# Two-layer transformer trunk with mixed self-attention, cross-attention and feed-forward blocks

A Trainium2 kernel in raw Bass, and a series of changes to it. Each change is traced through the code, then its result is given.

The sync queue streams weights from DRAM through four `raw` slots. ACT and DVE prepare a high and a low part of each weight tile, counted by `hi_ready` and `lo_ready`, and PE multiplies them into PSUM and counts `tile_used`. PE also transposes activations into PSUM banks, from which ACT's `heads` and DVE's `rests` write the high and low operand chunks, counted by `split_hi` and `split_lo`. Work such as operand preparation, norms and attention is written as generators whose `yield` steps are interleaved with the weight tiles of a group. Each engine runs its own program, and semaphore waits order the engines and the DMA queues.

## The inputs

The reference program's inputs, by name, type and shape:

~~~text
x: float32 [1, 256, 2048]
mem: float32 [1, 256, 2048]
mem_norm: float32 [2048]
mem_wkv: float32 [2048, 1024]
norms: float32 [2, 6, 2048]
xattn_wq: float32 [2, 2048, 512]
xattn_wo: float32 [2, 512, 2048]
ffn_w1: float32 [2, 2048, 8192]
ffn_w2: float32 [2, 8192, 2048]
ab_w_in: float32 [1, 2048, 6152]
ab_w_out: float32 [1, 2048, 2048]
fox_b_f: float32 [1, 8]
diff_lambda: float32 [1, 4, 128]
diff_subln: float32 [1, 256]
cd_w_in: float32 [1, 2048, 4160]
cd_w_out: float32 [1, 2048, 2048]
mla_q_norm: float32 [1, 512]
mla_kv_norm: float32 [1, 512]
mla_w_uq: float32 [1, 512, 1536]
mla_w_ukv: float32 [1, 512, 2048]
~~~

## The kernel

This version passes the check below. Parts that the changes do not touch are left out, as marked.

~~~python
from contextlib import ExitStack
import math
import numpy as np
import concourse.bass as bass
from concourse import mybir
F32 = mybir.dt.float32
F32R = mybir.dt.float32r
ALU = mybir.AluOpType
ACT = mybir.ActivationFunctionType
AX_X = mybir.AxisListType.X
P = 128
SEQ = 256
HALVES = SEQ // P
D = 2048
CH = D // P
FFN = 4 * D
BLOCKS = FFN // 1024
EPS = 1e-6
HD = 128
FOX_W = 1024
DIFF_HEADS = 4
MLA_ROPE = 64
MLA_QK = HD + MLA_ROPE
MEM_LEN = 256
XW = 512
SCALE = HD ** -0.5
MLA_SCALE = MLA_QK ** -0.5
LAM_INIT = 0.8 - 0.6 * math.exp(0.0)
MASKED = -1e36
RAW = 4
RING = 4
TILE = 1024
LEAD = 3
C_ID, C_TRI, C_ONE, C_DIST, C_MASK, C_COS, C_SIN, C_END = np.cumsum([0, 128, 128, 128, 384, 384, 64, 64]).tolist()
GROUPS = [
# ... lines 36 to 48 left out
OUT_GROUPS = ("abo0", "abo1", "cdo0", "cdo1", "xo00", "xo01", "xo10", "xo11")
FFN_GROUPS = 3 * BLOCKS
FFN_TILES = BLOCKS * (16 + 2 * 8)
def col_banks(width):
    n = -(-width // 512)
    return [(c * (width // n), width // n) for c in range(n)]
# ... lines 55 to 72 left out
PLAN = plan_groups()
SPLITS = running([("mem", 8), ("a0", 8), ("o0a", 4), ("o0b", 4), ("x0", 8), ("xo0", 2), ("f0", 8), ("h0", 4 * BLOCKS),
                  ("a1", 8), ("c1", 4), ("o1a", 4), ("o1b", 4), ("x1", 8), ("xo1", 2), ("f1", 8), ("h1", 4 * BLOCKS)])
TURN_BANKS = [("gain", 1), ("mem_k", 2), ("cum", 1), ("fq", 4), ("fk", 4), ("dq", 4), ("dk", 4), ("xq0", 2),
              ("kpe", 1), ("mq", 4), ("kn0", 2), ("kn1", 2), ("qn", 4), ("qpe", 2), ("mk", 4), ("xq1", 2)]
TURNS = running(TURN_BANKS)
def turned_by(name):
    return int(dict(TURN_BANKS)[name] > 1), 1
TURNED_ACT = running([(n, turned_by(n)[0]) for n, _ in TURN_BANKS])
TURNED_DVE = running([(n, turned_by(n)[1]) for n, _ in TURN_BANKS])
UNITS = running([("fox", 8), ("diff", 8), ("x0", 4), ("mla", 8), ("moba", 8), ("x1", 4)])
NORMS = running([(n, 1) for n in ("mem", "a0", "sub", "pa0", "x0", "px0", "f0", "pf0",
                                  "a1", "c1", "pa1", "x1", "px1", "f1", "pf1")])
SQUARES = running([(n, 1) for n in ("mem", "a0", "sub", "x0", "f0", "a1", "c1", "x1", "f1")])
GAIN_COL = {"mem": 0, "a0": 16, "x0": 32, "f0": 48, "a1": 64, "x1": 80, "f1": 96, "q": 112, "kv": 116}
POST = {"pa0": (0, 1), "px0": (0, 3), "pf0": (0, 5), "pa1": (1, 1), "px1": (1, 3), "pf1": (1, 5)}
POST_AT = {n: i for i, n in enumerate(POST)}
BEFORE = {"x0": "pa0", "f0": "px0", "a1": "pf0", "x1": "pa1", "f1": "px1"}
SMALL_LOADS, GAIN_LOADS = 3, 9
FOX_FIRST, MLA_FIRST = 5, 2
NEXT_GROUP = {"mem": "mem", "x0": "xq0", "f0": "ffn0", "a1": "cqkv", "x1": "xq1", "f1": "ffn1"}
PIECES = 4
PREFILL = 3
def at(i, per, static):
    return static if i is None else i * per + static
class Mlp:
    TILES, SPLITS, ACT, DVE = 64, 8, 2, 10
    def __init__(self, l):
        g = PLAN[f"ffn{l}"]
        self.l, self.g, self.t, self.a, self.v, self.s = l, g["index"], g["tile"], g["act"], g["dve"], SPLITS[f"h{l}"]
    def up(self, b):
        return (self.g + b, self.t + 16 * b) if b < 2 else (self.g + 3 * b - 2, self.t + 32 * b - 16)
    def down(self, b, half):
        if b == 0:
            return self.g + 2 + half, self.t + 32 + 8 * half
        if b == BLOCKS - 1:
            return self.g + 3 * b + 1 + half, self.t + 32 * b + 16 + 8 * half
        return self.g + 3 * b + 2 + half, self.t + 32 * b + 32 + 8 * half
    def hid_dve(self, b):
        return self.v + (0 if b == 0 else 5 * b - 4)
    def y_dve(self, b, half):
        return self.v + (5 * b + 2 if b < BLOCKS - 1 else 5 * b + 1) + 2 * half
def trunk(nc, x, mem, mem_norm, mem_wkv, norms, xattn_wq, xattn_wo, ffn_w1, ffn_w2, ab_w_in, ab_w_out,
          fox_b_f, diff_lambda, diff_subln, cd_w_in, cd_w_out, mla_q_norm, mla_kv_norm, mla_w_uq, mla_w_ukv,
          consts, out):
    AB, CD = ab_w_in[0], cd_w_in[0]
    weights = {
# ... lines 120 to 129 left out
    with ExitStack() as ctx:
        def sb(name, shape, dt=F32, own=ctx):
            return own.enter_context(nc.sbuf_tensor(name, shape, dt))
        def sem(name):
            return ctx.enter_context(nc.semaphore(name))
        PS = ctx.enter_context(nc.psum_tensor("PS", [P, 8, 512], F32))
# ... lines 136 to 141 left out
        w_lo = sb("w_lo", [P, RING, TILE], F32R)
        const = sb("const", [P, C_END])
        mem_kT = sb("mem_kT", [P, 4, MEM_LEN])
        mem_v = sb("mem_v", [P, HALVES, XW])
        gain_rows = sb("gain_rows", [120, P])
        gain_col = sb("gain_col", [P, 120])
        small = sb("small", [P, 192])
# ... lines 149 to 169 left out
        sb("mixer_region", [P, 6 * 8 * SEQ + 2 * 1024 + 5 * SEQ])
        ident = const[:, C_ID:C_TRI]
        tri = const[:, C_TRI:C_ONE]
        ones = const[:, C_ONE:C_DIST]
        dist = const[:, C_DIST:C_MASK]
        mask = const[:, C_MASK:C_COS]
        cos = const[:, C_COS:C_SIN].rearrange("p (t r) -> p t r", t=2)
        sin = const[:, C_SIN:C_END].rearrange("p (t r) -> p t r", t=2)
        b_f = small[:, 0:8]
        gate_z = small[:, 8:24].rearrange("p (t h) -> p t h", t=2)
# ... lines 180 to 190 left out
        rstd_pre = small[:, 152:154]
        rstd_post = small[:, 154:156]
        rstd_c = small[:, 156:160]
        sumsq_post = small[:, 160:164]
        post_base = small[:, 164:166]
        sumsq_pre = small[:, 166:168]
        sumsq_c = small[:, 168:172]
        newton = small[:, 128:136]
        seed = small[:, 136:144]
        lam_rows = prob[:, 0, :]
        cumT = prob[0:8, 1, 0:SEQ]
        key_cum = v_b[:, :, :].rearrange("p t (h k) -> p (t h) k", k=SEQ)
        x_loaded, const_loaded, small_loaded, gain_rows_loaded = map(sem, ("x_loaded", "const_loaded", "small_loaded", "gain_rows_loaded"))
        mem_loaded = [sem(f"mem_loaded{p}") for p in range(PIECES)]
        raw_loaded = [sem(f"raw_loaded{s}") for s in range(RAW)]
        gain_loaded = sem("gain_loaded")
        hi_ready, lo_ready, tile_used = map(sem, ("hi_ready", "lo_ready", "tile_used"))
        evac_act, evac_dve = sem("evac_act"), sem("evac_dve")
        turn_done, turned_act, turned_dve = map(sem, ("turn_done", "turned_act", "turned_dve"))
        xturn_done, split_hi, split_lo = map(sem, ("xturn_done", "split_hi", "split_lo"))
        squares_act, var_ready, seed_ready, rstd_ready = map(
            sem, ("squares_act", "var_ready", "seed_ready", "rstd_ready"))
        resid_ready = sem("resid_ready")
        s_done, soft_ready, p_ready, pt_done, pt_ready, o_done, o_ready = map(
            sem, ("s_done", "soft_ready", "p_ready", "pt_done", "pt_ready", "o_done", "o_ready"))
        act_chain, dve_chain = sem("act_chain"), sem("dve_chain")
        gate_pe, gate_act, gate_dve = map(sem, ("gate_pe", "gate_act", "gate_dve"))
        key_cum_act, relu_act, relu_dve, lam_exp = map(sem, ("key_cum_act", "relu_act", "relu_dve", "lam_exp"))
        sub_scaled, rope_ready, lam_ready, out_stored = map(sem, ("sub_scaled", "rope_ready", "lam_ready", "out_stored"))
        y_zero, y_squares, y_gained = map(sem, ("y_zero", "y_squares", "y_gained"))
        def bank(index, c, t):
            return 4 * (index % 2) + 2 * t + c
        def side_of(name):
            return 4 * ((PLAN[name]["index"] + 1) % 2)
        def finished(eng, name):
            eng.wait_ge(tile_used, PLAN[name]["tile"] + PLAN[name]["tiles"])
        def evacuated(eng, name):
            g = PLAN[name]
            eng.wait_ge(evac_act, g["act"] + g["evacs"])
            eng.wait_ge(evac_dve, g["dve"] + g["evacs"])
        def turns_evacuated(eng, name):
            eng.wait_ge(turned_act, TURNED_ACT[name] + turned_by(name)[0])
            eng.wait_ge(turned_dve, TURNED_DVE[name] + turned_by(name)[1])
        def split(eng, name, banks):
            eng.wait_ge(split_hi, SPLITS[name] + banks)
            eng.wait_ge(split_lo, SPLITS[name] + banks)
        def sums(index, t, width):
            first, parts = bank(index, 0, t), col_banks(width)
            if len(parts) == 1:
                return PS[:, first, 0:width]
            return PS[:, first:first + 2, 0:parts[0][1]]
        def like(to, width):
            n = len(col_banks(width))
            return to if n == 1 else to.rearrange("p (c w) -> p c w", c=n)
        def operand_bank(name, pair):
            return 4 * ((PLAN[NEXT_GROUP[name]]["index"] + 1) % 2) + pair % 4
        def chained(*sides):
            for side in sides:
                yield from side
        def wait_then(wait, side):
            wait()
            yield from side
# ... lines 253 to 280 left out
                    self.qpe, self.kpe = qpeT[r:r + 64, j // 2, :], kpeT[r:r + 64, :]
                self.exp_scale = 1.0 if family == "fox" else self.scale
                self.dv = 2 * HD if family == "diff" else HD
                self.parts = [(0, 0, P), (1, P, 2 * P)] if self.causal else [(0, 0, 2 * P), (1, 2 * P, 2 * P)]
                self.cols = sum(p[2] for p in self.parts)
        def units(family, a=0, b=8):
            return [Unit(family, n) for n in range(a, b)]
        block = ctx.enter_context(nc.Block())
        @block.sync
        def _(sp):
            def piece(of, p):
                return of[:, :, p * D // PIECES:(p + 1) * D // PIECES]
            sp.dma_start(const[:, :], consts).then_inc(const_loaded, 16)
            for p in range(PIECES):
                sp.dma_start(piece(rows, p), piece(mem[0].rearrange("(t p) d -> p t d", p=P), p)).then_inc(mem_loaded[p], 16)
            def load(i, dma, source, per, width):
                slot = dma % RAW
                if i is not None or dma >= RAW:
                    sp.wait_ge(hi_ready, at(i, Mlp.TILES, 2 * dma - 2 * RAW + 2))
                    sp.wait_ge(lo_ready, at(i, Mlp.TILES, 2 * dma - 2 * RAW + 2))
                sp.dma_start(raw[:, slot, 0:2 * per * width].rearrange("p (c w) -> p c w", w=width), source)\
                    .then_inc(raw_loaded[slot], 16)
            def load_group(name):
                g = PLAN[name]
                w, col = weights[name]
                height = 2 * g["per"] * P
                for n in range(g["tiles"] // 2):
                    if name == "mem" and n == RAW:
                        sp.dma_start(resid[:, :, :], x[0].rearrange("(t p) d -> p t d", p=P)).then_inc(x_loaded, 16)
                    source = w[n * height:(n + 1) * height, col:col + g["width"]].rearrange("(c p) w -> p c w", p=P)
                    load(None, g["tile"] // 2 + n, source, g["per"], g["width"])
            def load_up(l, i, b, tile):
                for n in range(8):
                    source = ffn_w1[l][2 * n * P:2 * (n + 1) * P, bass.ds(at(i, 2048, b * 1024), 1024)]
                    load(i, tile // 2 + n, source.rearrange("(c p) w -> p c w", p=P), 1, 1024)
            def load_down(l, i, b, tile):
                for half in range(2):
                    for n in range(4):
                        source = ffn_w2[l][bass.ds(at(i, 2048, b * 1024 + 2 * n * P), 2 * P), 1024 * half:1024 * (half + 1)]
                        load(i, tile // 2 + 4 * half + n, source.rearrange("(c p) w -> p c w", p=P), 1, 1024)
            for name, chunks, _, _ in GROUPS:
                if chunks is not None:
                    load_group(name)
                    continue
                l = int(name[3])
                m = Mlp(l)
                load_up(l, None, 0, m.up(0)[1])
                load_up(l, None, 1, m.up(1)[1])
                load_down(l, None, 0, m.down(0, 0)[1])
                with sp.Fori(0, (BLOCKS - 2) // 2) as i:
                    for b in (1, 2):
                        load_up(l, i, b + 1, m.up(b + 1)[1])
                        load_down(l, i, b, m.down(b, 0)[1])
                load_down(l, None, BLOCKS - 1, m.down(BLOCKS - 1, 0)[1])
            for p in range(PIECES):
                sp.wait_ge(resid_ready, 2 * PIECES * POST_AT["pf1"] + 2 * p + 2)
                sp.dma_start(piece(out[0].rearrange("(t p) d -> p t d", p=P), p), piece(resid, p)).then_inc(out_stored, 16)
            sp.wait_ge(out_stored, 16 * PIECES)
        @block.gpsimd
        def _(pool):
            for to, source in ((b_f, fox_b_f[0:1, :].to_broadcast([P, 8])),
                               (subln[:, :], diff_subln[0:1, :].to_broadcast([P, 2 * HD])),
                               (lam_rows, diff_lambda.rearrange("a b d -> a (b d)").to_broadcast([P, 4 * HD]))):
                pool.dma_start(to, source).then_inc(small_loaded, 16)
            for name, (l, i) in POST.items():
                if name[1] == "a":
                    pool.wait_ge(o_done, UNITS["diff" if l == 0 else "moba"] + 8)
                else:
                    pool.wait_ge(resid_ready, 2 * PIECES * POST_AT[name])
                pool.dma_start(gain_row[:, :], norms[l, i:i + 1, :].to_broadcast([P, D])).then_inc(gain_loaded, 16)
        @block.scalar
        def _(act):
            chain = [0]
            def link(ins):
                chain[0] += 1
                ins.then_inc(act_chain, 1)
                act.wait_ge(act_chain, chain[0])
# ... lines 358 to 369 left out
            def stream_group(name, side=iter(()), first=0, count=None, done=0):
                g = PLAN[name]
                stream(None, g["tile"] + first, count or g["tiles"], g["per"] * g["width"], side, done)
            def prefill(name, first=0):
                if name.startswith("ffn"):
                    stream(None, PLAN[name]["tile"], PREFILL, TILE)
                else:
                    stream_group(name, first=first, count=PREFILL)
            def evacuate(name, to, scale=None):
                g = PLAN[name]
                finished(act, name)
                nc.scalar.activation(like(to, g["width"]), sums(g["index"], 0, g["width"]), ACT.Copy,
                                     scale=rstd_pre[:, 0:1] if scale is None else scale).then_inc(evac_act, 1)
            def turned(name, to, side):
                n = dict(TURN_BANKS)[name] // 2
                act.wait_ge(turn_done, TURNS[name] + n)
                nc.scalar.activation(to[:, 0:2 * n, :].rearrange("p (b c) s -> p b (c s)", c=2), PS[:, side:side + n, :], ACT.Copy)\
                    .then_inc(turned_act, 1)
            def heads(name, pair, b, to=x_hi, gain=None):
                act.wait_ge(xturn_done, SPLITS[name] + pair + 1)
                c = 2 * pair
                if gain is None:
                    nc.scalar.activation(to[:, c:c + 2, :].rearrange("p c s -> p (c s)"), PS[:, b, :], ACT.Copy).then_inc(split_hi, 1)
                    return
                nc.scalar.activation(to[:, c, :], PS[:, b, 0:SEQ], ACT.Copy, scale=gain_col[:, gain + c:gain + c + 1])
                nc.scalar.activation(to[:, c + 1, :], PS[:, b, SEQ:2 * SEQ], ACT.Copy,
                                     scale=gain_col[:, gain + c + 1:gain + c + 2]).then_inc(split_hi, 1)
            def rstd_seed(name, width=2):
                act.wait_ge(var_ready, NORMS[name] + 1)
                link(nc.scalar.activation(newton[:, 0:width], var[:, 0:width], ACT.Ln))
                nc.scalar.activation(seed[:, 0:width], newton[:, 0:width], ACT.Exp, scale=-0.5).then_inc(seed_ready, 1)
            def row_squares(source, scratch):
                for t in range(HALVES):
                    ins = nc.scalar.activation(scratch(t), source[:, t, :], ACT.Square, accum_out=sumsq_pre[:, t:t + 1])
                ins.then_inc(squares_act, 1)
            def side_operand(name):
                for pair in range(4, 8):
                    heads(name, pair, operand_bank(name, pair), gain=GAIN_COL[name])
                    yield
                row_squares(resid, lambda t: rows[:, t, :])
# ... lines 410 to 412 left out
                act.wait_ge(rstd_ready, NORMS[name] + 1)
            def handover(name):
                for pair in range(4):
                    heads(name, pair, operand_bank(name, pair), gain=GAIN_COL[name])
            def attend(us, side):
                for s in range(len(us) + 2):
                    if 1 <= s <= len(us):
                        a = us[s - 1]
                        act.wait_ge(pt_done, a.u + 1)
                        if a.u >= 2:
                            act.wait_ge(o_done, a.u - 1)
                        nc.scalar.activation(prob[:, a.u % 2, 0:a.cols], PS[:, side + 2, 0:a.cols], ACT.Copy).then_inc(pt_ready, 1)
                    if s < len(us):
                        a = us[s]
                        act.wait_ge(soft_ready, a.u + 1)
# ... lines 428 to 456 left out
            def mixer_out(names, last_proj, family, o_names, sub, norm, following):
# ... lines 458 to 461 left out
                for pair in range(4):
                    heads(o_names[0], pair, side + pair)
                stream_group(first, attend(units(family), side), 0, 8, PREFILL)
                prefill(first, 8)
# ... lines 466 to 472 left out
                for pair in range(4):
                    heads(o_names[1], pair, side + pair, x_hi[:, 8:16, :])
                stream_group(first, first=8, count=8, done=PREFILL)
                out_projection(names, norm, following)
            def cross(l):
                handover(f"x{l}")
                stream_group(f"xq{l}", side_operand(f"x{l}"), done=PREFILL)
                prefill(f"xo{l}0")
# ... lines 481 to 484 left out
                for pair in range(2):
                    heads(f"xo{l}", pair, pair)
                stream_group(f"xo{l}0", done=PREFILL)
                out_projection((f"xo{l}0", f"xo{l}1"), f"px{l}", f"ffn{l}")
            def mlp(l, following):
# ... lines 490 to 506 left out
                def y_row_squares(half):
                    for t in range(HALVES):
                        act.wait_ge(evac_dve, m.y_dve(BLOCKS - 1, half) + t + 1)
                        ins = nc.scalar.activation(x_hi[:, 4 * t:4 * t + 4, :].rearrange("p c s -> p (c s)"),
                                                   y_acc[:, t, 1024 * half:1024 * (half + 1)], ACT.Square,
                                                   accum_out=sumsq_post[:, 2 * half + t:2 * half + t + 1])
                    ins.then_inc(y_squares, 1)
# ... lines 514 to 518 left out
                def up(i, b, side=iter(()), done=0):
                    stream(i, m.up(b)[1], 16, 1024, side, done)
                def down(i, b, half, side=iter(())):
                    stream(i, m.down(b, half)[1], 8, 1024, side)
                handover(f"f{l}")
                up(None, 0, side_operand(f"f{l}"), PREFILL)
                up(None, 1, hidden(None, 0))
                down(None, 0, 0, hidden(None, 1))
                down(None, 0, 1)
                with act.Fori(0, (BLOCKS - 2) // 2) as i:
                    for b in (1, 2):
                        up(i, b + 1)
                        down(i, b, 0, hidden(i, b + 1))
                        down(i, b, 1)
                down(None, BLOCKS - 1, 0)
                down(None, BLOCKS - 1, 1, side_last())
                if following:
                    prefill(following)
                y_row_squares(1)
                rstd_seed(f"pf{l}")
            gain_loads = [(gain_rows[0:16, :], mem_norm)]
            for n, (l, i) in enumerate([(0, 0), (0, 2), (0, 4), (1, 0), (1, 2), (1, 4)]):
                gain_loads.append((gain_rows[16 + 16 * n:32 + 16 * n, :], norms[l, i]))
            gain_loads += [(gain_rows[112:116, :], mla_q_norm[0]), (gain_rows[116:120, :], mla_kv_norm[0])]
            assert len(gain_loads) == GAIN_LOADS
            for to, source in gain_loads:
                act.dma_start(to, source.rearrange("(c p) -> c p", p=P)).then_inc(gain_rows_loaded, 16)
            act.wait_ge(turned_dve, TURNED_DVE["gain"] + 1)
            handover("mem")
            prefill("mem")
            def side_first():
                for pair in range(4, 8):
                    heads("mem", pair, operand_bank("mem", pair), gain=GAIN_COL["mem"])
                    yield
                for p in range(PIECES):
                    act.wait_ge(mem_loaded[p], 16)
                row_squares(rows, lambda t: (qT_a, kT_a)[t][:, :, :].rearrange("p h s -> p (h s)"))
                act.wait_ge(lam_ready, 1)
                nc.scalar.activation(lam[:, 2:4], lam[:, 0:2], ACT.Exp).then_inc(lam_exp, 1)
                yield
                rstd_seed("mem")
                for pair in range(8):
                    act.wait_ge(tile_used, 2 * pair + 2)
                    heads("a0", pair, operand_bank("mem", pair), gain=GAIN_COL["a0"])
                    yield
                act.wait_ge(rstd_ready, NORMS["mem"] + 1)
            stream_group("mem", side_first(), done=PREFILL)
            def side_memory():
                g = PLAN["mem"]
                finished(act, "mem")
                nc.scalar.activation(qT_b[:, 0:2, :].rearrange("p h s -> p (h s)"), PS[:, bank(g["index"], 0, 0), :], ACT.Copy,
                                     scale=rstd_pre[:, 0:1])
                nc.scalar.activation(mem_v[:, 0, :], PS[:, bank(g["index"], 1, 0), :], ACT.Copy, scale=rstd_pre[:, 0:1])\
                    .then_inc(evac_act, 1)
# ... lines 573 to 582 left out
            def side_value(name, to):
                evacuate(name, to[:, 0, :])
                yield
# ... lines 586 to 614 left out
            mlp(0, "cqkv")
            handover("a1")
            stream_group("cqkv", side_operand("a1"), done=PREFILL)
            def side_latent():
                evacuate("cqkv", rows[:, 0, 0:1024])
                yield
            stream_group("kpe", side_latent())
            def side_low_rank():
# ... lines 623 to 634 left out
                for pair in range(4):
                    heads("c1", pair, side_of("mq") + pair, c_hi, GAIN_COL["q"])
                    yield
                act.wait_ge(rstd_ready, NORMS["c1"] + 1)
            stream_group("mq", side_low_rank())
            stream_group("uq0", side_turn("mq", qT_b, "uq0"))
            def side_query(name, first):
                evacuate(name, rows[:, 0, first:first + 768], rstd_c[:, 0:1])
                yield
# ... lines 644 to 674 left out
        def _(dve):
            chain = [0]
            def link(ins):
                chain[0] += 1
                ins.then_inc(dve_chain, 1)
                dve.wait_ge(dve_chain, chain[0])
# ... lines 681 to 689 left out
            def stream_group(name, side=iter(()), first=0, count=None, done=0):
                g = PLAN[name]
                stream(None, g["tile"] + first, count or g["tiles"], g["per"] * g["width"], side, done)
            def prefill(name, first=0):
                if name.startswith("ffn"):
                    stream(None, PLAN[name]["tile"], PREFILL, TILE)
                else:
                    stream_group(name, first=first, count=PREFILL)
            def evacuate(name, to, scale=None):
                g = PLAN[name]
                finished(dve, name)
                nc.vector.tensor_scalar(like(to, g["width"]), sums(g["index"], 1, g["width"]),
                                        rstd_pre[:, 1:2] if scale is None else scale, None, ALU.mult).then_inc(evac_dve, 1)
            def turned(name, to, side):
# ... lines 704 to 706 left out
                nc.vector.tensor_copy(to[:, 2 * n:2 * banks, :].rearrange("p (b c) s -> p b (c s)", c=2), PS[:, side + n:side + banks, :])\
                    .then_inc(turned_dve, 1)
            def rests(name, pair, b, hi=x_hi, lo=x_lo, gain=None):
                dve.wait_ge(split_hi, SPLITS[name] + pair + 1)
                c = 2 * pair
                if gain is None:
                    nc.vector.tensor_tensor(lo[:, c:c + 2, :].rearrange("p c s -> p (c s)"), PS[:, b, :],
                                            hi[:, c:c + 2, :].rearrange("p c s -> p (c s)").bitcast(F32), ALU.subtract)\
                        .then_inc(split_lo, 1)
                    return
                nc.vector.scalar_tensor_tensor(out=lo[:, c, :], in0=PS[:, b, 0:SEQ], scalar=gain_col[:, gain + c:gain + c + 1],
                                               in1=hi[:, c, :].bitcast(F32), op0=ALU.mult, op1=ALU.subtract)
                nc.vector.scalar_tensor_tensor(out=lo[:, c + 1, :], in0=PS[:, b, SEQ:2 * SEQ],
                                               scalar=gain_col[:, gain + c + 1:gain + c + 2],
                                               in1=hi[:, c + 1, :].bitcast(F32), op0=ALU.mult, op1=ALU.subtract)\
                    .then_inc(split_lo, 1)
            def squares(scratch, source, to):
                return nc.vector.tensor_tensor_reduce(scratch, source, source, 1.0, 0.0, ALU.mult, ALU.add, to)
# ... lines 725 to 732 left out
            def row_rstd(name, width, length, source, to):
                dve.wait_ge(squares_act, SQUARES[name] + 1)
                nc.vector.tensor_scalar(var[:, 0:width], source, 1.0 / length, EPS, ALU.mult, ALU.add).then_inc(var_ready, 1)
                refine(name, width, to)
            def post_rstd(name):
                nc.vector.scalar_tensor_tensor(out=var[:, 0:2], in0=sumsq_post[:, 2:4], scalar=1.0 / D, in1=post_base[:, :],
                                               op0=ALU.mult, op1=ALU.add).then_inc(var_ready, 1)
                refine(name, 2, rstd_post[:, :])
            def post_first():
                link(nc.vector.tensor_scalar(post_base[:, :], sumsq_post[:, 0:2], 1.0 / D, EPS, ALU.mult, ALU.add))
# ... lines 743 to 749 left out
            def side_operand(name):
# ... lines 751 to 755 left out
                yield
            def handover(name):
                update((0, 1))
                for pair in range(4):
                    rests(name, pair, operand_bank(name, pair), gain=GAIN_COL[name])
                update((2, 3))
            def attend(us, side):
                for s in range(len(us) + 2):
                    if s < len(us):
                        a = us[s]
                        S, L = PS[:, side + a.u % 2, 0:a.cols], logit[:, a.u % 2, 0:a.cols]
# ... lines 767 to 785 left out
                    if s >= 2:
# ... lines 787 to 793 left out
                        for t in range(HALVES):
                            O = PS[:, side + 3, t * a.dv:(t + 1) * a.dv]
# ... lines 796 to 850 left out
            def cross(l):
                handover(f"x{l}")
                stream_group(f"xq{l}", side_operand(f"x{l}"), done=PREFILL)
                prefill(f"xo{l}0")
# ... lines 855 to 862 left out
            def mlp(l, following):
# ... lines 864 to 904 left out
                def up(i, b, side=iter(()), done=0):
                    stream(i, m.up(b)[1], 16, 1024, side, done)
                def down(i, b, half, side=iter(())):
                    stream(i, m.down(b, half)[1], 8, 1024, side)
                def zero_sums():
# ... lines 910 to 912 left out
                    dve.wait_ge(y_zero, HALVES * (l + 1))
                handover(f"f{l}")
                up(None, 0, chained(side_operand(f"f{l}"), zero_sums()), PREFILL)
                up(None, 1, hidden(None, 0))
# ... lines 917 to 924 left out
                down(None, BLOCKS - 1, 1, side_last())
                if following:
                    prefill(following)
                for _ in accumulate(None, BLOCKS - 1, 1):
                    pass
                gained_sums(1)
                dve.wait_ge(y_squares, 2 * l + 2)
                dve.wait_ge(y_gained, 4 * l + 4)
                post_rstd(f"pf{l}")
            dve.wait_ge(turn_done, TURNS["gain"] + 1)
            nc.vector.tensor_copy(gain_col[:, :], PS[:, 0, 0:120]).then_inc(turned_dve, 1)
            dve.wait_ge(turned_dve, TURNED_DVE["gain"] + 1)
            for pair in range(4):
                rests("mem", pair, operand_bank("mem", pair), gain=GAIN_COL["mem"])
            prefill("mem")
            def side_first():
                for pair in range(4, 8):
                    rests("mem", pair, operand_bank("mem", pair), gain=GAIN_COL["mem"])
                    if pair == 6:
                        dve.wait_ge(small_loaded, 16 * SMALL_LOADS)
                        for n in range(2):
                            ins = nc.vector.tensor_tensor_reduce(logit[:, 0, n * HD:(n + 1) * HD], lam_rows[:, 2 * n * HD:(2 * n + 1) * HD],
                                                                 lam_rows[:, (2 * n + 1) * HD:(2 * n + 2) * HD], 1.0, 0.0, ALU.mult,
                                                                 ALU.add, lam[:, n:n + 1])
                        ins.then_inc(lam_ready, 1)
                        nc.vector.tensor_scalar(subln[:, :], subln[:, :], 1.0 - LAM_INIT, None, ALU.mult)
                    yield
                yield
                row_rstd("mem", 2, D, sumsq_pre[:, :], rstd_pre[:, :])
                dve.wait_ge(lam_exp, 1)
                link(nc.vector.tensor_tensor(lam[:, 4:5], lam[:, 3:4], lam[:, 2:3], ALU.subtract))
                link(nc.vector.tensor_scalar(lam[:, 4:5], lam[:, 4:5], -LAM_INIT, None, ALU.add))
                for pair in range(8):
                    rests("a0", pair, operand_bank("mem", pair), gain=GAIN_COL["a0"])
                    yield
            stream_group("mem", side_first(), done=PREFILL)
            def side_memory():
                g = PLAN["mem"]
                finished(dve, "mem")
                nc.vector.tensor_scalar(qT_b[:, 2:4, :].rearrange("p h s -> p (h s)"), PS[:, bank(g["index"], 0, 1), :],
                                        rstd_pre[:, 1:2], None, ALU.mult)
                nc.vector.tensor_scalar(mem_v[:, 1, :], PS[:, bank(g["index"], 1, 1), :], rstd_pre[:, 1:2], None, ALU.mult)\
                    .then_inc(evac_dve, 1)
                yield
                yield
# ... lines 970 to 975 left out
            def side_value(name, to):
                evacuate(name, to[:, 1, :])
                yield
# ... lines 979 to 1018 left out
            mlp(0, "cqkv")
            handover("a1")
            stream_group("cqkv", side_operand("a1"), done=PREFILL)
            def side_latent():
                evacuate("cqkv", rows[:, 1, 0:1024])
                yield
            stream_group("kpe", side_latent())
            def rotate(source, to, t, heads, done):
                c = cos[:, t:t + 1, :].to_broadcast([P, heads, 32])
                s = sin[:, t:t + 1, :].to_broadcast([P, heads, 32])
                t1, t2 = source[:, :, 0:32], source[:, :, 32:64]
                a = logit[:, 0, 0:32 * heads].rearrange("p (h r) -> p h r", h=heads)
                b = logit[:, 1, 0:32 * heads].rearrange("p (h r) -> p h r", h=heads)
                nc.vector.tensor_tensor(a, t1, c, ALU.mult)
                link(nc.vector.tensor_tensor(b, t2, s, ALU.mult))
# ... lines 1034 to 1062 left out
            def side_query(name, first):
                evacuate(name, rows[:, 1, first:first + 768], rstd_c[:, 2:3])
                yield
# ... lines 1066 to 1103 left out
        def _(pe):
# ... lines 1105 to 1124 left out
            def stream_group(name, side=iter(()), operand=None, first=0, count=None, hi=x_hi, lo=x_lo):
                g = PLAN[name]
                products(None, g["tile"] + first, count or g["tiles"], g["index"], g["per"], g["width"], g["chunks"],
                         hi, lo, operand, first * g["per"], side)
            def operand_of(name, base=0):
                def operand(ch):
                    if ch % 2 == 0 and ch >= base:
                        split(pe, name, (ch - base) // 2 + 1)
# ... lines 1133 to 1138 left out
            def turn(name, source, side):
                for b in range(dict(TURN_BANKS)[name]):
                    turn_bank(side + b, source, (2 * b, 2 * b + 1)).then_inc(turn_done, 1)
            def row_chunk(first, step=P):
                return lambda j, t: rows[:, t, first + j * step:first + j * step + P]
            def turn_pair(name, pair, source):
                turn_bank(operand_bank(name, pair), source, (2 * pair, 2 * pair + 1)).then_inc(xturn_done, 1)
            def resid_chunk(j, t):
                return resid[:, t, j * P:(j + 1) * P]
            def updated(name, pair):
                pe.wait_ge(resid_ready, 2 * PIECES * POST_AT[BEFORE[name]] + 2 * (pair // 2) + 2)
            def handover(name):
                for pair in range(4):
                    updated(name, pair)
                    turn_pair(name, pair, resid_chunk)
# ... lines 1154 to 1159 left out
            def attend(us, side):
                for s in range(len(us) + 2):
                    if s < len(us):
# ... lines 1163 to 1165 left out
                        for t, col, keys in a.parts:
                            S = PS[:, side + a.u % 2, col:col + keys]
# ... lines 1168 to 1172 left out
                    if 1 <= s <= len(us):
# ... lines 1174 to 1177 left out
                        for col in range(0, a.cols, P):
                            mm = nc.tensor.transpose(PS[:, side + 2, col:col + P], logit[:, a.u % 2, col:col + P], ident)
                        mm.then_inc(pt_done, 1)
                    if s >= 2:
# ... lines 1182 to 1198 left out
            def mixer_out(names, last_proj, first_family, family, o_names, sub):
# ... lines 1200 to 1205 left out
                def attend_after_split():
                    split(pe, o_names[0], 4)
                    yield from attend(units(family), side)
                stream_group(first, attend_after_split(), operand_of(o_names[0]), 0, 8)
# ... lines 1210 to 1217 left out
            def cross(l):
                handover(f"x{l}")
                evacuated(pe, "abo0" if l == 0 else "cdo0")
                stream_group(f"xq{l}", side_operand(f"x{l}"), operand_of(f"x{l}"))
# ... lines 1222 to 1231 left out
            def mlp(l):
# ... lines 1233 to 1240 left out
                def up(i, b, side=iter(()), operand=None):
                    g, tile = m.up(b)
                    products(i, tile, 16, g, 1, 1024, CH, x_hi, x_lo, operand, 0, side)
                def down(i, b, half, side=iter(())):
                    g, tile = m.down(b, half)
                    products(i, tile, 8, g, 1, 1024, 8, h_hi[b % 2], h_lo[b % 2], None, 0, side)
                def sums_free(i, b, half):
                    pe.wait_ge(evac_dve, at(i, Mlp.DVE, m.y_dve(b, half) + 2))
                def hidden_split(i, b):
                    pe.wait_ge(split_hi, at(i, Mlp.SPLITS, m.s + 4 * b + 4))
                    pe.wait_ge(split_lo, at(i, Mlp.SPLITS, m.s + 4 * b + 4))
                handover(f"f{l}")
                evacuated(pe, f"xo{l}0")
                up(None, 0, side_operand(f"f{l}"), operand_of(f"f{l}"))
# ... lines 1255 to 1259 left out
                with pe.Fori(0, (BLOCKS - 2) // 2) as i:
                    for b in (1, 2):
                        sums_free(i, b - 1, 0)
                        up(i, b + 1)
                        sums_free(i, b - 1, 1)
                        down(i, b, 0, hidden(i, b + 1))
                        hidden_split(i, b + 1)
                        down(i, b, 1)
                sums_free(None, BLOCKS - 2, 0)
                down(None, BLOCKS - 1, 0)
                sums_free(None, BLOCKS - 2, 1)
                down(None, BLOCKS - 1, 1)
            pe.wait_ge(const_loaded, 16)
            pe.wait_ge(gain_rows_loaded, 16 * GAIN_LOADS)
            nc.tensor.transpose(PS[:, 0, 0:120], gain_rows[:, :], ident[0:120, 0:120]).then_inc(turn_done, 1)
            def mem_pair(pair):
                pe.wait_ge(mem_loaded[pair // 2], 16)
                turn_pair("mem", pair, row_chunk(0))
            for pair in range(4):
                mem_pair(pair)
            def side_first():
                for pair in range(4, 8):
                    split(pe, "mem", pair - 3)
                    mem_pair(pair)
                    yield
                yield
                pe.wait_ge(x_loaded, 16)
                for pair in range(8):
                    if pair < 4:
                        split(pe, "mem", pair + 5)
                    else:
                        split(pe, "a0", pair - 3)
                    turn_pair("mem", pair, resid_chunk)
                    yield
            pe.wait_ge(turned_dve, TURNED_DVE["gain"] + 1)
            stream_group("mem", side_first(), operand_of("mem"))
            split(pe, "a0", 8)
            def side_memory():
                yield
                evacuated(pe, "mem")
# ... lines 1300 to 1306 left out
            def side_gate():
# ... lines 1308 to 1317 left out
                for t in range(HALVES):
                    mm = nc.tensor.transpose(PS[0:8, side + 3, t * P:(t + 1) * P], cum[:, t, :], ident)
                mm.then_inc(turn_done, 1)
                yield
                turns_evacuated(pe, "cum")
                for h in range(8):
                    mm = nc.tensor.matmul(PS[:, side + h // 2, (h % 2) * SEQ:(h % 2 + 1) * SEQ],
                                          ident[0:8, h:h + 1].to_broadcast([8, P]), cumT, start=True, stop=True)
                mm.then_inc(gate_pe, 1)
                yield
# ... lines 1328 to 1341 left out
            mlp(0)
            handover("a1")
            pe.wait_ge(evac_dve, Mlp(0).y_dve(BLOCKS - 1, 0) + 2)
            stream_group("cqkv", side_operand("a1"), operand_of("a1"))
# ... lines 1346 to 1348 left out
            def side_low_rank():
# ... lines 1350 to 1352 left out
                for t in range(HALVES):
                    mm = nc.tensor.transpose(PS[:, side_of("mq"), t * P:(t + 1) * P], rows[:, t, 1088:1216], ident)
                mm.then_inc(turn_done, 1)
                yield
# ... lines 1357 to 1361 left out
            stream_group("mq", side_low_rank())
            split(pe, "c1", 4)
            stream_group("uq0", side_turn("mq", "uq0"), hi=c_hi, lo=c_lo)
            turns_evacuated(pe, "mq")
# ... lines 1366 to 1411 left out
_INS = ["x", "mem", "mem_norm", "mem_wkv", "norms", "xattn_wq", "xattn_wo", "ffn_w1", "ffn_w2", "ab_w_in", "ab_w_out",
        "fox_b_f", "diff_lambda", "diff_subln", "cd_w_in", "cd_w_out", "mla_q_norm", "mla_kv_norm", "mla_w_uq", "mla_w_ukv"]
def kernel(**inputs):
# ... lines 1415 to 1419 left out
    for name in _INS + ["consts"]:
        a = np.ascontiguousarray(inputs[name]) if name != "consts" else shape_constants()
        arrays[f"in_{name}_dram"] = a
        args.append(nc.dram_tensor(f"in_{name}_dram", a.shape, _mybir.dt.from_np(a.dtype), kind="ExternalInput").ap())
    args.append(nc.dram_tensor("out_0_dram", (1, SEQ, D), F32, kind="ExternalOutput").ap())
# ... lines 1425 to 1428 left out
~~~

## The check

Each version is built for the chip and then run in the instruction-level simulator with its race detector on. The run must end, and the outputs must be finite and agree with the reference within bounds. A version can fail by a data race (a PSUM bank conflict among them), a semaphore race, a deadlock, NaN or inf, wrong values, a read of memory that it has not written, or a refusal by the build. The simulator fills memory that was never written with NaN and refuses most reads of bytes that still belong to an earlier tile.

## Change 1, to the kernel above

~~~diff
--- before.py
+++ after.py
@@ -88,7 +88,7 @@
 POST = {"pa0": (0, 1), "px0": (0, 3), "pf0": (0, 5), "pa1": (1, 1), "px1": (1, 3), "pf1": (1, 5)}
 POST_AT = {n: i for i, n in enumerate(POST)}
 BEFORE = {"x0": "pa0", "f0": "px0", "a1": "pf0", "x1": "pa1", "f1": "px1"}
-SMALL_LOADS, GAIN_LOADS = 3, 9
+SMALL_LOADS, GAIN_LOADS = 3, 4
 FOX_FIRST, MLA_FIRST = 5, 2
 NEXT_GROUP = {"mem": "mem", "x0": "xq0", "f0": "ffn0", "a1": "cqkv", "x1": "xq1", "f1": "ffn1"}
 PIECES = 4
@@ -200,7 +200,7 @@
         lam_rows = prob[:, 0, :]
         cumT = prob[0:8, 1, 0:SEQ]
         key_cum = v_b[:, :, :].rearrange("p t (h k) -> p (t h) k", k=SEQ)
-        x_loaded, const_loaded, small_loaded, gain_rows_loaded = map(sem, ("x_loaded", "const_loaded", "small_loaded", "gain_rows_loaded"))
+        x_loaded, ident_loaded, const_loaded, small_loaded, gain_rows_loaded = map(sem, ("x_loaded", "ident_loaded", "const_loaded", "small_loaded", "gain_rows_loaded"))
         mem_loaded = [sem(f"mem_loaded{p}") for p in range(PIECES)]
         raw_loaded = [sem(f"raw_loaded{s}") for s in range(RAW)]
         gain_loaded = sem("gain_loaded")
@@ -290,9 +290,17 @@
         def _(sp):
             def piece(of, p):
                 return of[:, :, p * D // PIECES:(p + 1) * D // PIECES]
-            sp.dma_start(const[:, :], consts).then_inc(const_loaded, 16)
-            for p in range(PIECES):
+            def load_mem(p):
                 sp.dma_start(piece(rows, p), piece(mem[0].rearrange("(t p) d -> p t d", p=P), p)).then_inc(mem_loaded[p], 16)
+            sp.dma_start(ident, consts[:, C_ID:C_TRI]).then_inc(ident_loaded, 16)
+            prenorms = norms.rearrange("l (i two) (c p) -> (l i) two c p", two=2, p=P)[:, 0]
+            gain_loads = [(gain_rows[0:16, :], mem_norm.rearrange("(c p) -> c p", p=P)),
+                          (gain_rows[16:112, :], prenorms),
+                          (gain_rows[112:116, :], mla_q_norm[0].rearrange("(c p) -> c p", p=P)),
+                          (gain_rows[116:120, :], mla_kv_norm[0].rearrange("(c p) -> c p", p=P))]
+            for to, source in gain_loads:
+                sp.dma_start(to, source).then_inc(gain_rows_loaded, 16)
+            load_mem(0)
             def load(i, dma, source, per, width):
                 slot = dma % RAW
                 if i is not None or dma >= RAW:
@@ -305,7 +313,10 @@
                 w, col = weights[name]
                 height = 2 * g["per"] * P
                 for n in range(g["tiles"] // 2):
+                    if name == "mem" and 1 <= n < PIECES:
+                        load_mem(n)
                     if name == "mem" and n == RAW:
+                        sp.dma_start(const[:, C_TRI:C_END], consts[:, C_TRI:C_END]).then_inc(const_loaded, 16)
                         sp.dma_start(resid[:, :, :], x[0].rearrange("(t p) d -> p t d", p=P)).then_inc(x_loaded, 16)
                     source = w[n * height:(n + 1) * height, col:col + g["width"]].rearrange("(c p) w -> p c w", p=P)
                     load(None, g["tile"] // 2 + n, source, g["per"], g["width"])
@@ -338,6 +349,7 @@
             sp.wait_ge(out_stored, 16 * PIECES)
         @block.gpsimd
         def _(pool):
+            pool.wait_ge(mem_loaded[0], 16)
             for to, source in ((b_f, fox_b_f[0:1, :].to_broadcast([P, 8])),
                                (subln[:, :], diff_subln[0:1, :].to_broadcast([P, 2 * HD])),
                                (lam_rows, diff_lambda.rearrange("a b d -> a (b d)").to_broadcast([P, 4 * HD]))):
@@ -536,20 +548,15 @@
                     prefill(following)
                 y_row_squares(1)
                 rstd_seed(f"pf{l}")
-            gain_loads = [(gain_rows[0:16, :], mem_norm)]
-            for n, (l, i) in enumerate([(0, 0), (0, 2), (0, 4), (1, 0), (1, 2), (1, 4)]):
-                gain_loads.append((gain_rows[16 + 16 * n:32 + 16 * n, :], norms[l, i]))
-            gain_loads += [(gain_rows[112:116, :], mla_q_norm[0]), (gain_rows[116:120, :], mla_kv_norm[0])]
-            assert len(gain_loads) == GAIN_LOADS
-            for to, source in gain_loads:
-                act.dma_start(to, source.rearrange("(c p) -> c p", p=P)).then_inc(gain_rows_loaded, 16)
             act.wait_ge(turned_dve, TURNED_DVE["gain"] + 1)
-            handover("mem")
+            for pair in range(2):
+                heads("mem", pair, operand_bank("mem", pair), gain=GAIN_COL["mem"])
             prefill("mem")
             def side_first():
-                for pair in range(4, 8):
+                for pair in range(2, 8):
                     heads("mem", pair, operand_bank("mem", pair), gain=GAIN_COL["mem"])
-                    yield
+                    if pair % 2:
+                        yield
                 for p in range(PIECES):
                     act.wait_ge(mem_loaded[p], 16)
                 row_squares(rows, lambda t: (qT_a, kT_a)[t][:, :, :].rearrange("p h s -> p (h s)"))
@@ -557,6 +564,7 @@
                 nc.scalar.activation(lam[:, 2:4], lam[:, 0:2], ACT.Exp).then_inc(lam_exp, 1)
                 yield
                 rstd_seed("mem")
+                yield
                 for pair in range(8):
                     act.wait_ge(tile_used, 2 * pair + 2)
                     heads("a0", pair, operand_bank("mem", pair), gain=GAIN_COL["a0"])
@@ -934,11 +942,11 @@
             dve.wait_ge(turn_done, TURNS["gain"] + 1)
             nc.vector.tensor_copy(gain_col[:, :], PS[:, 0, 0:120]).then_inc(turned_dve, 1)
             dve.wait_ge(turned_dve, TURNED_DVE["gain"] + 1)
-            for pair in range(4):
+            for pair in range(2):
                 rests("mem", pair, operand_bank("mem", pair), gain=GAIN_COL["mem"])
             prefill("mem")
             def side_first():
-                for pair in range(4, 8):
+                for pair in range(2, 8):
                     rests("mem", pair, operand_bank("mem", pair), gain=GAIN_COL["mem"])
                     if pair == 6:
                         dve.wait_ge(small_loaded, 16 * SMALL_LOADS)
@@ -948,12 +956,14 @@
                                                                  ALU.add, lam[:, n:n + 1])
                         ins.then_inc(lam_ready, 1)
                         nc.vector.tensor_scalar(subln[:, :], subln[:, :], 1.0 - LAM_INIT, None, ALU.mult)
-                    yield
+                    if pair % 2:
+                        yield
                 yield
                 row_rstd("mem", 2, D, sumsq_pre[:, :], rstd_pre[:, :])
                 dve.wait_ge(lam_exp, 1)
                 link(nc.vector.tensor_tensor(lam[:, 4:5], lam[:, 3:4], lam[:, 2:3], ALU.subtract))
                 link(nc.vector.tensor_scalar(lam[:, 4:5], lam[:, 4:5], -LAM_INIT, None, ALU.add))
+                yield
                 for pair in range(8):
                     rests("a0", pair, operand_bank("mem", pair), gain=GAIN_COL["a0"])
                     yield
~~~

The change moves the gain loads to the sync queue, splits the constant load, spreads the `mem` loads and delays the small loads, and regroups ACT and DVE `side_first`. Two things are to be checked: whether PE's first `transpose` is ordered after the `ident` load that signals `ident_loaded`, and whether the regrouped ACT and DVE steps and PE's unchanged `side_first` never wait on one another in a circle.

SP issues the `ident` load first and `const[:, C_TRI:C_END]` later, before the first `load` that waits, so both complete unaided. PE's first `transpose` follows `pe.wait_ge(const_loaded, 16)`, not a wait on `ident_loaded`. Both loads span 128 partitions, so each runs on 16 DMA engines. The Trainium skill, "DMA: Bandwidth & Descriptors", states that a semaphore increment lands only after every earlier write of that SDMA engine. Sixteen increments of `const_loaded` therefore cover `ident`. The gain wait is 64, from four loads of 16.

ACT and DVE had 4 + 1 + 8 = 13 steps; they now have 3 + 1 + 1 + 8 = 13, so the `a0` pairs stay at steps 6 to 13. ACT's step 1 (pairs 2, 3) needs PE's four turns issued before streaming, and DVE's step 1 needs ACT's through `split_hi`. PE's steps 1 to 4 need `mem` splits 1 to 4, complete after that step 1. Steps 2 and 3 need those PE turns. ACT's step 4 needs `lam_ready` from DVE's step 3, and `rstd_seed` in step 5 meets `row_rstd` in step 5. Each of these waits points backwards or to its partner, so no circle forms.

Verdict: it passes the check.

Result: the version passed the check.

## Change 2, on top of change 1

~~~diff
--- before.py
+++ after.py
@@ -349,7 +349,7 @@
             sp.wait_ge(out_stored, 16 * PIECES)
         @block.gpsimd
         def _(pool):
-            pool.wait_ge(mem_loaded[0], 16)
+            pool.wait_ge(mem_loaded[PIECES - 1], 16)
             for to, source in ((b_f, fox_b_f[0:1, :].to_broadcast([P, 8])),
                                (subln[:, :], diff_subln[0:1, :].to_broadcast([P, 2 * HD])),
                                (lam_rows, diff_lambda.rearrange("a b d -> a (b d)").to_broadcast([P, 4 * HD]))):
@@ -963,7 +963,6 @@
                 dve.wait_ge(lam_exp, 1)
                 link(nc.vector.tensor_tensor(lam[:, 4:5], lam[:, 3:4], lam[:, 2:3], ALU.subtract))
                 link(nc.vector.tensor_scalar(lam[:, 4:5], lam[:, 4:5], -LAM_INIT, None, ALU.add))
-                yield
                 for pair in range(8):
                     rests("a0", pair, operand_bank("mem", pair), gain=GAIN_COL["a0"])
                     yield
@@ -1279,21 +1278,25 @@
                 down(None, BLOCKS - 1, 0)
                 sums_free(None, BLOCKS - 2, 1)
                 down(None, BLOCKS - 1, 1)
-            pe.wait_ge(const_loaded, 16)
+            pe.wait_ge(ident_loaded, 16)
             pe.wait_ge(gain_rows_loaded, 16 * GAIN_LOADS)
             nc.tensor.transpose(PS[:, 0, 0:120], gain_rows[:, :], ident[0:120, 0:120]).then_inc(turn_done, 1)
             def mem_pair(pair):
                 pe.wait_ge(mem_loaded[pair // 2], 16)
                 turn_pair("mem", pair, row_chunk(0))
-            for pair in range(4):
+            for pair in range(2):
                 mem_pair(pair)
             def side_first():
-                for pair in range(4, 8):
-                    split(pe, "mem", pair - 3)
+                for pair in range(2, 8):
+                    if pair >= 4:
+                        split(pe, "mem", pair - 3)
                     mem_pair(pair)
-                    yield
+                    if pair % 2:
+                        yield
+                yield
                 yield
                 pe.wait_ge(x_loaded, 16)
+                pe.wait_ge(const_loaded, 16)
                 for pair in range(8):
                     if pair < 4:
                         split(pe, "mem", pair + 5)
~~~

The change makes PE wait on `ident_loaded` first and `const_loaded` later, regroups its `mem` turns, drops a DVE `yield` and delays the small loads. Two things are to be checked: whether every reader of `const` beyond `ident` runs after `const_loaded`, and whether DVE's earlier `a0` `rests` can get `split_hi` while ACT's `heads` wait on `tile_used` for tiles DVE must still split.

SP issues `const[:, C_TRI:C_END]` before any `load` that waits, so `const_loaded` reaches 16 unaided. PE waits for it before the `a0` turns. `rotate`, the printed reader of `cos` and `sin`, runs on DVE after `rests("a0", ...)`, which need those turns through `split_hi`. Early PE work uses `ident`, covered by `ident_loaded`. This place holds.

The `mem` group has 16 tiles, and `PREFILL` leaves 13. ACT's `side_first` has 3 + 1 + 1 + 8 = 13 steps, one beside each tile. Its step s follows tile s + 2, and its last step waits for `tile_used` of 2 * 7 + 2 = 16, which needs ACT's own tile 15. DVE now has 3 + 1 + 8 = 12 steps, so its `rests` for `a0` pair 7 follows tile 14 and precedes tile 15.

That `rests` waits for `split_hi` of 8 + 8 = 16, from ACT's pair 7 `heads`. ACT waits for `tile_used` 16. PE cannot use tile 15 without `lo_ready` 16. DVE would supply it only after that `rests`. The circle is closed.

Verdict: it deadlocks.

Result: the version deadlocked.

~~~text
DeadlockException: Deadlock detected!
simulate(): machine quiescent with 41 timeline(s) still parked — deadlock:
  core 0 I-1345: parked on SemWait { wait: SyncWait { sync_type: semaphore, id: 135, ant_name: Some("o_done"), wait_mode: sem_ge_imm, wait_value: Some(16), wait_reg: None }, receive_overhead_ns: 8 }
  core 0 I-1460: parked on SemWait { wait: SyncWait { sync_type: semaphore, id: 116, ant_name: Some("tile_used"), wait_mode: sem_ge_imm, wait_value: Some(16), wait_reg: None }, receive_overhead_ns: 4 }
  core 0 I-4003: parked on SemWait { wait: SyncWait { sync_type: semaphore, id: 123, ant_name: Some("split_hi"), wait_mode: sem_ge_imm, wait_value: Some(16), wait_reg: None }, receive_overhead_ns: 7 }
[cut]
~~~

## Change 3, on top of change 1

~~~diff
--- before.py
+++ after.py
@@ -349,7 +349,7 @@
             sp.wait_ge(out_stored, 16 * PIECES)
         @block.gpsimd
         def _(pool):
-            pool.wait_ge(mem_loaded[0], 16)
+            pool.wait_ge(mem_loaded[PIECES - 1], 16)
             for to, source in ((b_f, fox_b_f[0:1, :].to_broadcast([P, 8])),
                                (subln[:, :], diff_subln[0:1, :].to_broadcast([P, 2 * HD])),
                                (lam_rows, diff_lambda.rearrange("a b d -> a (b d)").to_broadcast([P, 4 * HD]))):
@@ -564,7 +564,6 @@
                 nc.scalar.activation(lam[:, 2:4], lam[:, 0:2], ACT.Exp).then_inc(lam_exp, 1)
                 yield
                 rstd_seed("mem")
-                yield
                 for pair in range(8):
                     act.wait_ge(tile_used, 2 * pair + 2)
                     heads("a0", pair, operand_bank("mem", pair), gain=GAIN_COL["a0"])
@@ -963,7 +962,6 @@
                 dve.wait_ge(lam_exp, 1)
                 link(nc.vector.tensor_tensor(lam[:, 4:5], lam[:, 3:4], lam[:, 2:3], ALU.subtract))
                 link(nc.vector.tensor_scalar(lam[:, 4:5], lam[:, 4:5], -LAM_INIT, None, ALU.add))
-                yield
                 for pair in range(8):
                     rests("a0", pair, operand_bank("mem", pair), gain=GAIN_COL["a0"])
                     yield
@@ -1279,21 +1277,24 @@
                 down(None, BLOCKS - 1, 0)
                 sums_free(None, BLOCKS - 2, 1)
                 down(None, BLOCKS - 1, 1)
-            pe.wait_ge(const_loaded, 16)
+            pe.wait_ge(ident_loaded, 16)
             pe.wait_ge(gain_rows_loaded, 16 * GAIN_LOADS)
             nc.tensor.transpose(PS[:, 0, 0:120], gain_rows[:, :], ident[0:120, 0:120]).then_inc(turn_done, 1)
             def mem_pair(pair):
                 pe.wait_ge(mem_loaded[pair // 2], 16)
                 turn_pair("mem", pair, row_chunk(0))
-            for pair in range(4):
+            for pair in range(2):
                 mem_pair(pair)
             def side_first():
-                for pair in range(4, 8):
-                    split(pe, "mem", pair - 3)
+                for pair in range(2, 8):
+                    if pair >= 4:
+                        split(pe, "mem", pair - 3)
                     mem_pair(pair)
-                    yield
+                    if pair % 2:
+                        yield
                 yield
                 pe.wait_ge(x_loaded, 16)
+                pe.wait_ge(const_loaded, 16)
                 for pair in range(8):
                     if pair < 4:
                         split(pe, "mem", pair + 5)
~~~

The change splits PE's constant wait into `ident_loaded` and `const_loaded`, pairs PE's `mem` turns, drops one `yield` from ACT and DVE `side_first`, and delays the small loads. Two things are to be checked: whether ACT's `tile_used` wait of `2 * pair + 2` needs only tiles already streamed at that step, and whether every use of `const` beyond `ident` follows `const_loaded`.

The `mem` group has 16 tiles; `PREFILL` is 3, which leaves 13 to stream, and the version it starts from has 3 + 1 + 1 + 8 = 13 ACT steps to go beside them. There ACT's `a0` pair p sits in step 6 + p, following tile 8 + p, and its wait of `2 * pair + 2` needs tile 2p + 1. For pair 7 both are tile 15, so there is no slack. With the `yield` after `rstd_seed("mem")` gone, pair p sits in step 5 + p, following tile 7 + p. Pairs 0 to 6 still hold: pair 6 needs tile 13. Pair 7 needs tile 15 but follows only tile 14.

ACT therefore waits for `tile_used` 16 with 15 tiles made. PE needs `hi_ready` 16 to use the last tile, and ACT itself must make it after this wait. DVE, moved by the same step, waits for `split_hi` 16 from ACT's pair 7 `heads`.

PE's `const_loaded` wait precedes the `a0` turns, and SP issues that load without a prior wait, so the constants are ordered. The circle on ACT remains.

Verdict: it deadlocks.

Result: the version deadlocked.

~~~text
DeadlockException: Deadlock detected!
simulate(): machine quiescent with 17 timeline(s) still parked — deadlock:
  core 0 I-1345: parked on SemWait { wait: SyncWait { sync_type: semaphore, id: 135, ant_name: Some("o_done"), wait_mode: sem_ge_imm, wait_value: Some(16), wait_reg: None }, receive_overhead_ns: 8 }
  core 0 I-1458: parked on SemWait { wait: SyncWait { sync_type: semaphore, id: 116, ant_name: Some("tile_used"), wait_mode: sem_ge_imm, wait_value: Some(16), wait_reg: None }, receive_overhead_ns: 4 }
  core 0 I-4003: parked on SemWait { wait: SyncWait { sync_type: semaphore, id: 123, ant_name: Some("split_hi"), wait_mode: sem_ge_imm, wait_value: Some(16), wait_reg: None }, receive_overhead_ns: 7 }
[cut]
~~~
